# A change to a kernel

A Trainium2 kernel in Tile for eight cores. Each change is traced through the code before it is run; then its result is given, and at the end why.

## The inputs

From the reference program:

~~~python
D_MODEL = 1024
BATCH = 1
SEQ = 512
DEPTH = 1
ATTN_HEADS = 8
HEAD_DIM = 64
ATTN_WIDTH = ATTN_HEADS * HEAD_DIM
IDX_HEADS = 8
IDX_DIM = 64
TOPK_MAX = 256
Q_BLOCK = 128
POOL_WINDOWS = (2, 4, 8, 16)
POOL_GROUPS = len(POOL_WINDOWS)
POOL_WIDTH = D_MODEL - ATTN_WIDTH
POOL_GROUP_DIM = POOL_WIDTH // POOL_GROUPS
REL_BUCKETS = 32
REL_MAX_DIST = 128
N_GROUPS = 4
EXPERTS_PER_GROUP = 8
N_EXPERTS = N_GROUPS * EXPERTS_PER_GROUP
TOP_K_INNER = 2
D_EXPERT = 256
LN_EPS = 1e-5
DEEPNORM_ALPHA = (2 * DEPTH) ** 0.25
DEEPNORM_BETA = (8 * DEPTH) ** -0.25
Q_OFF = 0
K_OFF = Q_OFF + ATTN_WIDTH
V_OFF = K_OFF + ATTN_WIDTH
IQ_OFF = V_OFF + ATTN_WIDTH
IK_OFF = IQ_OFF + IDX_HEADS * IDX_DIM
IW_OFF = IK_OFF + IDX_DIM
P_OFF = IW_OFF + IDX_HEADS
IN_WIDTH = P_OFF + POOL_WIDTH
kernel_name = 'hybrid_dsa_pool_hmoe_deepnorm'
_drawn_inputs = setup_float32
def setup_float32(seed: int = 0) -> dict:
    key = jax.random.key(0)
    ks = jax.random.split(key, 17)
    nrm = lambda k, shape, s: jax.random.normal(k, shape, jnp.float32) * s
    col_scale = jnp.ones((IN_WIDTH,), jnp.float32).at[V_OFF:IQ_OFF].set(DEEPNORM_BETA)
    return {
        'x': nrm(ks[0], (BATCH, SEQ, D_MODEL), 1.0),
        'w_in': nrm(ks[1], (DEPTH, D_MODEL, IN_WIDTH), D_MODEL ** -0.5) * col_scale,
        'w_pool': nrm(ks[2], (DEPTH, POOL_GROUPS, POOL_GROUP_DIM, POOL_GROUP_DIM), POOL_GROUP_DIM ** -0.5),
        'pool_scale': 1.0 + nrm(ks[3], (DEPTH, POOL_WIDTH), 0.05),
        'w_out': nrm(ks[4], (DEPTH, D_MODEL, D_MODEL), D_MODEL ** -0.5) * DEEPNORM_BETA,
        'rel_bias': nrm(ks[5], (REL_BUCKETS, ATTN_HEADS), 0.5),
        'ln1_g': 1.0 + nrm(ks[6], (DEPTH, D_MODEL), 0.05),
        'ln1_b': nrm(ks[7], (DEPTH, D_MODEL), 0.02),
        'w_r1': nrm(ks[8], (DEPTH, D_MODEL, N_GROUPS), D_MODEL ** -0.5),
        'b_r1': nrm(ks[9], (DEPTH, N_GROUPS), 0.01),
        'w_r2': nrm(ks[10], (DEPTH, D_MODEL, N_EXPERTS), D_MODEL ** -0.5),
        'b_r2': nrm(ks[11], (DEPTH, N_EXPERTS), 0.01),
        'w_gate': nrm(ks[12], (DEPTH, N_EXPERTS, D_MODEL, D_EXPERT), D_MODEL ** -0.5),
        'w_up': nrm(ks[13], (DEPTH, N_EXPERTS, D_MODEL, D_EXPERT), D_MODEL ** -0.5),
        'w_down': nrm(ks[14], (DEPTH, N_EXPERTS, D_EXPERT, D_MODEL), D_EXPERT ** -0.5) * DEEPNORM_BETA,
        'ln2_g': 1.0 + nrm(ks[15], (DEPTH, D_MODEL), 0.05),
        'ln2_b': nrm(ks[16], (DEPTH, D_MODEL), 0.02),
    }
def setup_float32(seed=0):
    import zlib
    import numpy as np
    out = dict(_drawn_inputs(seed))
    spreads = {}
    factors = {'pool_scale': 3.225, 'rel_bias': 2.778, 'b_r1': 29.891, 'b_r2': 8.0, 'ln2_b': 2.861}
    for name, (base, spread) in spreads.items():
        noise = np.random.default_rng([zlib.crc32(name.encode()), seed]).standard_normal(out[name].shape)
        drawn = base * np.exp(spread * noise) if base else spread * noise
        out[name] = __import__('jax').numpy.asarray(drawn.astype(out[name].dtype))
    for name, factor in factors.items():
        out[name] = (out[name] * factor).astype(out[name].dtype)
    return out
def setup_inputs():
    return {k: jnp.asarray(v).astype(jnp.bfloat16) for k, v in setup_float32(0).items()}
~~~

## The kernel

This version passes the check below. Parts that the changes do not touch are left out, as marked.

~~~python
import math
from statistics import NormalDist
import ml_dtypes
import numpy as np
import concourse.bass as bass
from concourse import mybir
F = mybir.ActivationFunctionType
A = mybir.AluOpType
X = mybir.AxisListType.X
BF = mybir.dt.bfloat16
F32 = mybir.dt.float32
U32 = mybir.dt.uint32
I32 = mybir.dt.int32
ENG = mybir.EngineType
NEG = -1.0e30
LOW = -(2.0 ** 127)
ALPHA = 2.0 ** 0.25
EPS = 1e-5
GROUP = [list(range(8))]
CAP = 64
NIT = 4
def input_shard_spec():
    c = ("core_a", "core_b", "hbm")
    return {
        "x": (None, c, None),
        "w_gate": (None, c, None, None),
        "w_up": (None, c, None, None),
        "w_down": (None, c, None, None),
    }
def _rel_bucket(n):
    n = np.maximum(n, 0)
    nf = np.maximum(n, 1).astype(np.float32)
    large = 16 + (np.log(nf / np.float32(16)) / np.float32(math.log(8.0)) * np.float32(16)).astype(np.int32)
    large = np.minimum(large, 31)
    return np.where(n < 16, n, large)
def _consts():
# ... lines 37 to 45 left out
    iota = np.tile(np.arange(64, dtype=np.float32), (128, 1))
    strict -= 4096.0 * ident
    quad = np.tile(np.eye(32, dtype=np.float32), (4, 4)) / 1024.0
    cbf = np.concatenate([jrev, strict, quad], axis=1).astype(bf)
    thr = np.tile(np.arange(1, 9, dtype=np.float32) * CAP, (128, 1))
# ... lines 51 to 57 left out
    band = np.zeros((8, 128, 3, 128), np.float32)
# ... lines 59 to 86 left out
def kernel(tc, ins, outs):
    nc = tc.nc
    PE, V, S, G = nc.tensor, nc.vector, nc.scalar, nc.gpsimd
    id_np, cbf_np, cf_np, oh_np, band_np, caus_np, row_np = _consts()
    id_d = nc.inline_tensor(id_np, name="id_const")
    cbf_d = nc.inline_tensor(cbf_np, name="cbf_const")
    cf_d = nc.inline_tensor(cf_np, name="cf_const")
    oh_d = nc.inline_tensor(oh_np, name="oh_const")
    band_d = nc.inline_tensor(band_np, name="band_const")
    caus_d = nc.inline_tensor(caus_np, name="caus_const")
    row_d = nc.inline_tensor(row_np, name="row_const")
    tab_d = nc.dram_tensor("tab_scratch", [8, 1024], BF)
# ... lines 99 to 103 left out
        engines={ENG.PE, ENG.Activation, ENG.DVE, ENG.SP}
    ):
        def sb(name, shape, dt=BF, tag=None):
            return sp.tile(shape, dt, name=name, tag=tag or name)
        def ps(shape, dt=F32, tag="b"):
            return pp.tile(shape, dt, name="bank", tag=tag, bufs={"b": 3, "L": 4, "w": 1}[tag])
        wz = sb("wz", [128, 512])
        V.memset(wz[:], 0.0)
        p_warm = ps([128, 512], tag="w")
        def warm(n, w=256):
            for _ in range(n * 512 // w):
                PE.matmul(p_warm[:, 0:w], lhsT=wz[:, 0:128], rhs=wz[:, 0:w], start=True, stop=True)
# ... lines 116 to 122 left out
        cbf = sb("cbf", [128, 384])
# ... lines 124 to 131 left out
        band = sb("band", [128, 3, 128])
        bias = sb("bias", [128, 4, 512])
        w_o = sb("w_o", [128, 8, 1024])
        xr = sb("xr", [128, 512])
        wpl = sb("wpl", [64, 8, 128])
        pscale = sb("pscale", [128, 4])
# ... lines 138 to 144 left out
        def load(o, i, depth=3):
            d = nc.sync.dma_start(out=o, in_=i, allow_slow_non_contiguous=True)
            if len(loads) >= depth:
                tc.add_manual_dep(
                    d.ins, loads[-depth].ins.name,
                    mybir.DependencyInfo(mybir.DependencyClass.Sync, mybir.DependencyReason.DATA),
                    reason="bounded queue depth",
                )
            loads.append(d)
            return d
        V.memset(rbx[:], NEG)
        nc.sync.dma_start(out=xin[:], in_=xs_in[:, :])
        S.dma_start(out=idd[:], in_=id_d[:, :])
# ... lines 158 to 160 left out
        S.dma_start(out=ohc[:], in_=oh_d[:, :])
        S.dma_start(out=rbx[0:32, :], in_=ins["rel_bias"][:, :])
        S.preload_act_table(F.Exp)
        pid = nc.sync.partition_id()
# ... lines 165 to 182 left out
        onec = sb("onec", [128, 1], F32)
# ... lines 184 to 186 left out
        nhalf = sb("nhalf", [128, 1], F32)
# ... lines 188 to 219 left out
        ) as cc:
# ... lines 221 to 229 left out
            def iq_half(h):
                p_iq = ps([128, 2, 64], tag="L")
                for j in (2 * h, 2 * h + 1):
                    for k in range(8):
                        PE.matmul(p_iq[:, j - 2 * h, :], lhsT=w_iq[:, k, j * 128:(j + 1) * 128], rhs=xd[:, k, 0, :], start=(k == 0), stop=(k == 7))
                jj = slice(2 * h, 2 * h + 2)
                S.activation(iqblk[0:64, jj, 0:64], p_iq[0:64], F.Copy)
                V.tensor_copy(iqblk[64:128, jj, 64:128], p_iq[64:128])
# ... lines 238 to 251 left out
            for j in range(4):
                p_d = ps([128, 512], tag="L")
                PE.matmul(p_d[:], lhsT=iqblk[:, j, :], rhs=ikA[:], start=True, stop=True)
                if j % 2:
                    V.tensor_scalar(relu[:, j, :], p_d[:], 0.0, None, op0=A.max)
                else:
                    S.activation(relu[:, j, :], p_d[:], F.Relu)
            tab = sb("tab", [8, 1024])
            for hf in range(2):
                p_t = ps([8, 512])
                PE.matmul(p_t[:], lhsT=rbx[:], rhs=ohc[:, hf * 512:(hf + 1) * 512], start=True, stop=True)
                S.activation(tab[:, hf * 512:(hf + 1) * 512], p_t[:], F.Copy)
            S.dma_start(out=tab_d[:, :], in_=tab[:])
            off = 448 - pid * 64
            def toep(head0, nh, step):
                base = tab_d[head0:head0 + 1, bass.ds(off, 512)]
                return bass.AP(tensor=base.tensor, offset=base.offset, ap=[[1, 64], [step * 1024, nh], [1, 512]])
            wo_k = [4, 5, 6, 7, 0, 1, 2, 3]
            def wo_load(n):
                for _ in range(n):
                    k = wo_k.pop(0)
                    load(w_o[:, k, :], wout[:, k, :])
            wo_load(2)
            for a in range(2):
                load(bias[a * 64:(a + 1) * 64, :, :], toep(a, 4, 2))
            nc.sync.dma_start(out=cbf[:], in_=cbf_d[:, :])
            nc.sync.dma_start(out=band[:].rearrange("p a b -> p (a b)"), in_=band_d[bass.ds(pid, 1), :, :].rearrange("o p f -> (o p) f"))
            nc.sync.dma_start(out=wpl[:], in_=ins["w_pool"][0].rearrange("g (a c) d -> c (g a) d", a=2))
            nc.sync.dma_start(out=pscale[:], in_=ins["pool_scale"][0].rearrange("(g d) -> d g", d=128), allow_slow_non_contiguous=True)
            p_s = ps([128, 512])
            for j in range(4):
                PE.matmul(p_s[:], lhsT=wdiag[:, j, :], rhs=relu[:, j, :], start=(j == 0), stop=False, skip_group_check=True)
            st6 = sb("st6", [128, 6], F32)
            mv = sb("mv", [128, 2], F32)
            sig = sb("sig", [128, 1], F32)
            t = sb("t", [128, 1], F32)
            dn = sb("dn", [128, NIT], F32)
            V.bn_stats(st6[:], p_s[:])
            V.bn_aggr(mv[:], st6[:])
            G.tensor_tensor(sig[:], mv[:, 1:2], halfc[:], op=A.pow)
            G.tensor_scalar(pairm[:], dup, 1.0 / 1024.0, None, op0=A.mult)
            V.scalar_tensor_tensor(t[:], mv[:, 0:1], row[:, 0:1], row[:, 2:3], op0=A.mult, op1=A.add)
            cc.wait_inc(s_x, i2, acquire=[xA[:]])
            tok4 = (pidP % 2) * 256
            PE.matmul(p_s[:], lhsT=ident, rhs=caus[:], start=False, stop=True, skip_group_check=True)
            xb = sb("xb", [128, 512])
            S.activation(xb[:], p_s[:], F.Copy)
            p_k = ps([128, 256], tag="L")
            for k in range(8):
                PE.matmul(p_k[:], lhsT=wk[:, k, :], rhs=xA[:, k, bass.ds(tok4, 256)], start=(k == 0), stop=(k == 7))
            S.activation(ks[:], p_k[:], F.Copy)
            i3 = cc.remote_dma_broadcast_einops(kA[:], ks[:], remote_sem=s_k, repeat="R p f -> S p R f")
            p_q = ps([64, 512], tag="L")
            for k in range(8):
                PE.matmul(p_q[:], lhsT=wq[:, k, :], rhs=xA[:, k, :], start=(k == 0), stop=(k == 7))
            S.activation(qs[:], p_q[:], F.Copy, scale=0.125)
            i3q = cc.remote_dma_broadcast_einops(qA[:], qs[:], remote_sem=s_q, rearrange="R p (S f) -> S p R f")
            p_vu = ps([128, 4, 128])
            for tt in range(4):
                for k in range(8):
                    PE.matmul(p_vu[:, tt, :], lhsT=xA[:, k, tt * 128:(tt + 1) * 128], rhs=wvu[:, k, :, :].rearrange("p a f -> p (a f)"), start=(k == 0), stop=(k == 7))
            vs_done = S.activation(vs[:], p_vu[:, :, 0:64], F.Copy)
            S.activation(us[:], p_vu[:, :, 64:128], F.Copy)
            warm(3)
            i4 = cc.remote_dma_broadcast_einops(vA[:], vs[:].rearrange("p t f -> p (t f)"), remote_sem=s_v, repeat="R p f -> S p R f")
            def gated(d, gate):
                tc.add_manual_dep(
                    d.ins, gate.ins.name,
                    mybir.DependencyInfo(mybir.DependencyClass.Sync, mybir.DependencyReason.DATA),
                    reason="exchange first",
                )
            def gated_wo(n, gate):
                n0 = len(loads)
                wo_load(n)
                gated(loads[n0], gate)
            gated_wo(1, vs_done)
            junk = sb("junk", [128, 512])
            cnt = sb("cnt", [128, NIT + 1], F32)
            tm = sb("tm", [128, 1], F32)
            V.scalar_tensor_tensor(t[:], sig[:], row[:, 1:2], t[:], op0=A.mult, op1=A.add)
            V.tensor_scalar(dn[:], row[:, 4:4 + NIT], sig[:], None, op0=A.mult)
            for n in range(NIT):
                c = cnt[:, n:n + 1]
                V.tensor_scalar(junk[:], xb[:], t[:], 0.0, op0=A.is_ge, op1=A.add, accum_out=c)
                V.scalar_tensor_tensor(tm[:], dn[:, n:n + 1], -121.0, t[:], op0=A.mult, op1=A.add)
                V.scalar_tensor_tensor(t[:], c, dn[:, n:n + 1], tm[:], op0=A.mult, op1=A.add)
            ind = sb("ind", [128, 512], F32)
            m = sb("m", [128, 1], F32)
# ... lines 340 to 344 left out
            mb = sb("mb", [128, 512])
            bad = sb("bad", [128, 2], F32)
            V.tensor_scalar(ind[:], p_s[:], t[:], 0.0, op0=A.is_ge, op1=A.add, accum_out=c)
            V.scalar_tensor_tensor(y[:], ind[:], LOW, p_s[:], op0=A.mult, op1=A.add)
            V.tensor_tensor(m[:], row[:, 3:4], c, op=A.subtract)
            V.max(v8[:, 0:8], y[:])
            V.tensor_scalar(pen[:], row[:, 10:26], m[:], LOW, op0=A.is_ge, op1=A.mult)
            V.tensor_scalar(bad[:, 0:1], m[:], 16.5, None, op0=A.is_gt)
            V.scalar_tensor_tensor(v8b[:, 0:8], v8[:, 0:8], LOW / 2, pen[:, 0:8], op0=A.max, op1=A.add)
            V.scalar_tensor_tensor(bad[:, 1:2], m[:], -0.5, bad[:, 0:1], op0=A.is_lt, op1=A.add)
            V.match_replace(ind[:], v8b[:, 0:8], y[:], LOW)
            V.max(v8[:, 8:16], ind[:])
            V.scalar_tensor_tensor(v8b[:, 8:16], v8[:, 8:16], LOW / 2, pen[:, 8:16], op0=A.max, op1=A.add)
            V.match_replace(y[:], v8b[:, 8:16], ind[:], LOW)
            V.tensor_scalar(mb[:], y[:], -1.0e38, NEG, op0=A.is_gt, op1=A.mult)
            p_pl = ps([64, 4, 128])
            for o in range(4):
                PE.matmul(p_pl[:, o, :], lhsT=us[:, o, :], rhs=band[:, 0 if o == 0 else 1, :], start=True, stop=(o == 0))
                if o:
                    PE.matmul(p_pl[:, o, :], lhsT=us[:, o - 1, :], rhs=band[:, 2, :], start=False, stop=True)
            pls_done = S.activation(pls[:], p_pl[:].rearrange("p a b -> p (a b)"), F.Copy)
            p_fl = ps([1, 1])
            PE.matmul(p_fl[:], lhsT=bad[:, 1:2], rhs=onec[:], start=True, stop=True)
            fl = sb("fl", [1, 1], I32)
            S.activation(fl[:], p_fl[:], F.Copy)
            i5 = cc.remote_dma_broadcast_einops(plA[:], pls[:], remote_sem=s_pl, rearrange="R p (S f) -> S p R f")
            def small(o, i):
                nc.sync.dma_start(out=o, in_=i, allow_slow_non_contiguous=True)
            def spread(j, n):
                base = ins[n][0:1, :]
                if j < 2:
                    small(gb[:, j, :], bass.AP(tensor=base.tensor, offset=base.offset, ap=[[512, 2], [0, 64], [1, 512]]))
                else:
                    small(gq[:, j - 2, :], bass.AP(tensor=base.tensor, offset=base.offset, ap=[[256, 4], [0, 32], [1, 256]]))
            gated_wo(1, pls_done)
            small(cf[:], cf_d[:, :])
            small(br[:, 0:4], ins["b_r1"][:, :])
            small(br[:, 8:40], ins["b_r2"][:, :])
            wo_load(1)
            small(xr[0:64, :], xs_in[:, 0:512])
            wo_load(1)
            small(xr[64:128, :], xs_in[:, 512:1024])
            wo_load(1)
            spread(0, "ln1_g")
            wo_load(1)
            spread(1, "ln1_b")
            moe_loads = []
            for e in range(4):
                for m, n in ((0, "w_gate"), (1, "w_up")):
                    src = ins[n][0][e].rearrange("(k p) n -> p k n", p=128)
                    for h in range(2):
                        moe_loads.append((wgu[:, e, m, 4 * h:4 * h + 4], src[:, 4 * h:4 * h + 4]))
            for h in range(2):
                for e in range(4):
                    src = ins["w_down"][0][e].rearrange("(k p) n -> p k n", p=128)
                    moe_loads.append((wd[:, e, :, h * 512:(h + 1) * 512], src[:, :, h * 512:(h + 1) * 512]))
            def moe_load(n, gate=None):
                for _ in range(n):
                    d = load(*moe_loads.pop(0), depth=4)
                    if gate is not None:
                        gated(d, gate)
            moe_load(1)
            small(wr[:, :, 0:4], ins["w_r1"][0].rearrange("(k p) n -> p k n", p=128))
            moe_load(1)
            small(wr[:, :, 8:40], ins["w_r2"][0].rearrange("(k p) n -> p k n", p=128))
            moe_load(1)
            spread(2, "ln2_g")
            moe_load(1)
            spread(3, "ln2_b")
            moe_load(4)
            p_l = [ps([128, 512], tag="L") for _ in range(4)]
            for j in range(4):
                PE.matmul(p_l[j][:], lhsT=jrev, rhs=bias[:, j, :], start=True, stop=False, skip_group_check=True)
            cc.wait_inc(s_k, i3, acquire=[kA[:]])
            cc.wait_inc(s_q, i3q, acquire=[qA[:]])
            for a in range(2):
                pr = slice(a * 64, a * 64 + 64)
                S.activation(qblk[pr, :, a * 64:a * 64 + 64], qA[:].rearrange("p (j a) f -> p a j f", a=2)[:, a], F.Copy)
            for j in range(4):
                PE.matmul(p_l[j][:], lhsT=qblk[:, j, :], rhs=kA[:, 2 * j:2 * j + 2, :].rearrange("p t f -> p (t f)"), start=False, stop=True, skip_group_check=True)
            cc.wait_inc(s_v, i4, acquire=[vA[:]])
            cc.wait_inc(s_pl, i5, acquire=[plA[:]])
        catT = sb("catT", [128, 8, 64])
        fv = nc.values_load(fl[0:1, 0:1], engines=(ENG.DVE,), min_val=0, max_val=128)
        with tc.If(fv > 0):
            m8 = sb("m8", [128, 8], F32)
            V.tensor_copy(y[:], p_s[:])
            with tc.tile_critical(name="topk"):
                with V.Fori(0, 16):
                    V.max(m8[:], y[:])
                    V.match_replace(y[:], m8[:], y[:], LOW)
            V.tensor_scalar(mb[:], y[:], -1.0e38, NEG, op0=A.is_gt, op1=A.mult)
        lg = sb("lg", [128, 4, 512], F32)
        P = sb("P", [128, 4, 512])
# ... lines 439 to 442 left out
        PT = sb("PT", [128, 4, 4, 128])
        def soft1(j):
            V.tensor_tensor_reduce(lg[:, j, :], p_l[j][:], mb[:], -1.0, 3.0e38, A.add, A.min, nmax[:, j:j + 1])
            S.activation(P[:, j, :], lg[:, j, :], F.Exp, scale=-1.0, bias=nmax[:, j:j + 1], accum_out=den[:, j:j + 1])
        def soft2(j):
            V.reciprocal(rden[:, j:j + 1], den[:, j:j + 1])
            V.tensor_scalar(dg[:, j, :], ident, rden[:, j:j + 1], None, op0=A.mult)
        def trans(j):
            p_t = ps([128, 4, 128], tag="L")
            for tt in range(4):
                PE.matmul(p_t[:, tt, :], lhsT=P[:, j, tt * 128:(tt + 1) * 128], rhs=dg[:, j, :], start=True, stop=True)
            return p_t
        def evac(j, p_t, dve):
            if dve:
                V.tensor_copy(PT[:, j], p_t[:])
            else:
                S.activation(PT[:, j], p_t[:], F.Copy)
        def pv(j):
            p_av = ps([128, 64])
            for a in range(2):
                h = 2 * j + a
                for tt in range(4):
                    PE.matmul(p_av[a * 64:a * 64 + 64, :], lhsT=vA[:, h, tt * 64:(tt + 1) * 64], rhs=PT[:, j, tt, a * 64:a * 64 + 64], start=(tt == 0), stop=(tt == 3), skip_group_check=True)
            return p_av
        def cat(j, p_av):
            V.tensor_copy(catT[:, j, :], p_av[:])
        def oproj(j):
            for hf in range(2):
                PE.matmul(p_o[hf * 64:hf * 64 + 64, :], lhsT=catT[:, j, :], rhs=w_o[:, j, hf * 512:(hf + 1) * 512], start=False, stop=(j == 3), skip_group_check=True)
        soft1(0)
        soft1(1)
        warm(3)
        p_m = ps([128, 4, 64])
        pscf = sb("pscf", [128, 4], F32)
        S.activation(pscf[:], pscale[:], F.Copy)
        for g in range(4):
            for a in range(2):
                PE.matmul(p_m[:, g, :], lhsT=wpl[:, 2 * g + a, :], rhs=plA[:, 2 * g + a, :], start=(a == 0), stop=(a == 1))
        for g in range(4):
            S.activation(catT[:, 4 + g, :], p_m[:, g, :], F.Copy, scale=pscf[:, g:g + 1])
        soft1(2)
        soft2(0)
        warm(3)
        p0 = trans(0)
        warm(1)
        soft1(3)
        soft2(1)
        evac(0, p0, True)
        p1 = trans(1)
        p_o = ps([128, 512])
        for n, k in enumerate((4, 5, 6, 7)):
            for hf in range(2):
                PE.matmul(p_o[hf * 64:hf * 64 + 64, :], lhsT=catT[:, k, :], rhs=w_o[:, k, hf * 512:(hf + 1) * 512], start=(n == 0), stop=False, skip_group_check=True)
        a0 = pv(0)
        soft2(2)
        cat(0, a0)
        evac(1, p1, True)
        p2 = trans(2)
        oproj(0)
        warm(1)
        a1 = pv(1)
        evac(2, p2, False)
        soft2(3)
        cat(1, a1)
        p3 = trans(3)
        oproj(1)
        warm(1)
        a2 = pv(2)
        evac(3, p3, False)
        cat(2, a2)
        oproj(2)
        warm(1)
        a3 = pv(3)
        cat(3, a3)
        oproj(3)
        def ln_a(res, parts, w, mat, nm, wn=0):
            yy = sb("yy" + nm, [128, w], F32)
            sq = sb("sq" + nm, [128, w])
            n = len(parts)
            st = sb("st" + nm, [128, 2 * n], F32)
            p_st = ps([128, 2])
            warm(wn)
            PE.matmul(p_st[:], lhsT=onesf[:], rhs=epsr[:], start=True, stop=False)
            for h, p_y in enumerate(parts):
                hs = slice(h * w // n, (h + 1) * w // n)
                V.scalar_tensor_tensor(yy[:, hs], res[:, hs], ALPHA, p_y, op0=A.mult, op1=A.add, accum_out=st[:, 2 * h:2 * h + 1])
                S.activation(sq[:, hs], yy[:, hs], F.Square, accum_out=st[:, 2 * h + 1:2 * h + 2])
                PE.matmul(p_st[:], lhsT=mat, rhs=st[:, 2 * h:2 * h + 2], start=False, stop=(h == n - 1))
            return yy, p_st
        def ln_b(yy, p_st, w, g, nm):
            mv = sb("lmv" + nm, [128, 2], F32)
            nv = sb("nv" + nm, [128, 1], F32)
            rs = sb("rs" + nm, [128, 1], F32)
            u1 = sb("u1" + nm, [128, w], F32)
            V.tensor_copy(mv[:], p_st[:])
            V.scalar_tensor_tensor(nv[:], mv[:, 0:1], mv[:, 0:1], mv[:, 1:2], op0=A.mult, op1=A.subtract, reverse1=True)
            G.tensor_tensor(rs[:], nv[:], nhalf[:], op=A.pow)
            V.scalar_tensor_tensor(u1[:], yy[:], mv[:, 0:1], g, op0=A.subtract, op1=A.mult)
            return rs, u1
        def ln_c(rs, u1, b, o):
            return V.scalar_tensor_tensor(o, u1[:], rs[:], b, op0=A.mult, op1=A.add)
        hb = sb("hb", [128, 512])
        yy, p_st = ln_a(xr[:], [p_o[:, 0:256], p_o[:, 256:512]], 512, pairm[:], "1", 2)
        warm(7)
        rs, u1 = ln_b(yy, p_st, 512, gb[:, 0, :], "1")
        hb_done = ln_c(rs, u1, gb[:, 1, :], hb[:])
        moe_load(2, hb_done)
        hA = sb("hA", [128, 4, 1024])
        cA = sb("cA", [128, 4, 4])
        recv = sb("recv", [128, 2, 8, 256], tag="xA")
        oA = sb("oA", [128, 2, 8, 256], tag="w_iq")
        yp = sb("yp", [128, 4, 1024], tag="w_o")
        with tc.collective(replica_groups=GROUP, shared_outs=[hA[:], cA[:], recv[:], oA[:]], sems=7) as cc:
            s_h0, s_h1, s_c, s_y0, s_y1, s_o0, s_o1 = cc.sems
            s_y, s_o = (s_y0, s_y1), (s_o0, s_o1)
            j0 = cc.remote_dma_broadcast_einops(hA[:, :, 0:512], hb[0:64, :], remote_sem=s_h0, repeat="R (t i) f -> S (R i) t f", sizes=dict(t=4, i=16))
            j1 = cc.remote_dma_broadcast_einops(hA[:, :, 512:1024], hb[64:128, :], remote_sem=s_h1, repeat="R (t i) f -> S (R i) t f", sizes=dict(t=4, i=16))
            hT = sb("hT", [128, 2, 4, 64])
            p_h = ps([128, 4, 128], BF)
            for k in range(4):
                PE.transpose(p_h[:, k, :], hb[:, k * 128:(k + 1) * 128], ident)
            V.tensor_copy(hT[:].rearrange("p h c t -> p c h t"), p_h[:].rearrange("p c (h t) -> p c h t", h=2))
            p_r = ps([64, 40])
            PE.matmul(p_r[:], lhsT=ones[0:1, 0:64], rhs=br[:], start=True, stop=False)
            for k in range(8):
                PE.matmul(p_r[:], lhsT=hT[:, k // 4, k % 4, :], rhs=wr[:, k, :], start=False, stop=(k == 7))
            warm(10)
            gm = sb("gm", [64, 8], F32)
            gi = sb("gi", [64, 8], U32)
            V.max_with_indices(gm[:], gi[:], p_r[:, 0:8])
            gif = sb("gif", [64, 1], F32)
            V.tensor_copy(gif[:], gi[:, 0:1])
            gpen = sb("gpen", [64, 4], F32)
            V.tensor_scalar(gpen[:], row[0:64, 10:14], gif[:], NEG, op0=A.not_equal, op1=A.mult)
            lsel = sb("lsel", [64, 32], F32)
            V.tensor_tensor(lsel[:].rearrange("p (g e) -> p g e", g=4), p_r[:, 8:40].rearrange("p (g e) -> p g e", g=4), gpen[:].unsqueeze(2).to_broadcast([64, 4, 8]), op=A.add)
            em = sb("em", [64, 8], F32)
            V.max(em[:], lsel[:])
            nem = sb("nem", [64, 1], F32)
            V.tensor_scalar(nem[:], em[:, 0:1], -1.0, None, op0=A.mult)
            V.tensor_copy(top2[:, 0:2], em[:, 0:2])
            ngm = sb("ngm", [64, 1], F32)
            V.tensor_scalar(ngm[:], gm[:, 0:1], -1.0, None, op0=A.mult)
            E = sb("E", [64, 32], F32)
            S.activation(E[:], lsel[:], F.Exp, bias=nem[:])
            eg = sb("eg", [64, 4], F32)
            seg = sb("seg", [64, 1], F32)
            S.activation(eg[:], p_r[:, 0:4], F.Exp, bias=ngm[:], accum_out=seg[:])
            S.preload_act_table(F.Silu)
            mrk = sb("mrk", [64, 32], F32)
# ... lines 593 to 602 left out
            j2 = cc.remote_dma_broadcast_einops(cA[:], cmb[:], remote_sem=s_c, rearrange="R (t i) (S e) -> S (R i) t e", sizes=dict(t=4, i=16, e=4))
            cc.wait_inc(s_h0, j0, acquire=[hA[:, :, 0:512]])
            cc.wait_inc(s_h1, j1, acquire=[hA[:, :, 512:1024]])
            cc.wait_inc(s_c, j2, acquire=[cA[:]])
            msk = sb("msk", [128, 4, 4])
# ... lines 608 to 617 left out
            nxf = sb("nxf", [1, 1], F32)
            nxi = sb("nxi", [1, 1], I32)
            D = sb("D", [128, 4, 4, CAP])
            xg = sb("xg", [128, 8, 4 * CAP])
            wsl = sb("wsl", [128, 2], F32)
            DT = sb("DT", [128, 2, 4, 128])
            ys = sb("ys", [128, 2, 1024])
            sg = [sb("sg%d" % e, [128, 2, CAP], F32) for e in range(4)]
            aT = [sb("aT%d" % e, [128, 2, CAP]) for e in range(4)]
            yx = sb("yx", [128, 4, 1024], tag="lg")
            for tt in range(4):
                V.tensor_tensor(D[:, tt], iota.unsqueeze(1).to_broadcast([128, 4, CAP]), p_c[:, tt, :].unsqueeze(2).to_broadcast([128, 4, CAP]), op=A.is_equal)
            V.tensor_reduce(mx[:], p_c[0:1, 4, :], axis=X, op=A.max)
            V.tensor_scalar(nj[:], thr[0:1, :], mx[:], 0.0, op0=A.is_lt, op1=A.add, accum_out=nxf[:])
            V.tensor_scalar(nxf[:], nxf[:], 4.0, None, op0=A.mult)
            V.tensor_copy(nxi[:], nxf[:])
            V.tensor_copy(posf[:], p_c[:, 0:4, :])
            def gather(kk, act):
                p_g = ps([128, 2, 4 * CAP], tag="L")
                for b in range(2):
                    k = kk * 2 + b
                    for tt in range(4):
                        PE.matmul(p_g[:, b, :], lhsT=hA[:, tt, k * 128:(k + 1) * 128], rhs=D[:, tt].rearrange("p e c -> p (e c)"), start=(tt == 0), stop=(tt == 3))
                if act:
                    S.activation(xg[:, kk * 2:kk * 2 + 2, :], p_g[:], F.Copy)
                else:
                    V.tensor_copy(xg[:, kk * 2:kk * 2 + 2, :], p_g[:])
            gather(0, True)
            gather(1, True)
            nx = nc.values_load(nxi[0:1, 0:1], engines=(ENG.PE, ENG.Activation, ENG.DVE, ENG.Pool, ENG.SP), min_val=0, max_val=32)
            D2 = sb("D2", [128, 4, CAP])
            Dw = sb("Dw", [128, 4, CAP])
            xr2 = sb("xr2", [CAP, 1024], tag="plA")
            xg2 = sb("xg2", [128, 8, CAP], tag="kA")
            DT2 = sb("DT2", [CAP, 4, 128], tag="P")
            ys2 = sb("ys2", [CAP, 1024], tag="relu")
            sg2 = sb("sg2", [CAP, 256], F32)
            ar2 = sb("ar2", [CAP, 256])
            aT2 = sb("aT2", [128, 2, CAP])
            with tc.If(nx > 0):
                V.memset(yx[:], 0.0)
                with tc.For_i(0, nx) as i:
                    e = i % 4
                    pe = posf[:, :, bass.ds(e, 1)]
                    V.tensor_scalar(pe, pe, -float(CAP), None, op0=A.add)
                    V.tensor_tensor(D2[:], iota.unsqueeze(1).to_broadcast([128, 4, CAP]), pe.to_broadcast([128, 4, CAP]), op=A.is_equal)
                    V.tensor_tensor(Dw[:], D2[:], cA[:, :, bass.ds(e, 1)].to_broadcast([128, 4, CAP]), op=A.mult)
                    for hf in range(2):
                        p_g = ps([CAP, 512], tag="L")
                        for tt in range(4):
                            PE.matmul(p_g[:], lhsT=D2[:, tt, :], rhs=hA[:, tt, hf * 512:(hf + 1) * 512], start=(tt == 0), stop=(tt == 3))
                        V.tensor_copy(xr2[:, hf * 512:(hf + 1) * 512], p_g[:])
# ... lines 670 to 673 left out
                    p_f = ps([CAP, 2, 256], tag="L")
# ... lines 675 to 687 left out
                    for hf in range(2):
# ... lines 689 to 693 left out
                        for tt in range(4):
                            p_y = ps([128, 512], tag="L")
                            PE.matmul(p_y[:], lhsT=DT2[:, tt, :], rhs=ys2[:, hs], start=True, stop=True)
                            V.tensor_tensor(yx[:, tt, hs], p_y[:], yx[:, tt, hs], op=A.add)
            def gate_up(e):
                p_f = ps([128, 2, 2, CAP], tag="L")
                for mm in range(2):
                    for f in range(2):
                        for k in range(8):
                            PE.matmul(p_f[:, mm, f, :], lhsT=wgu[:, e, mm, k, f * 128:(f + 1) * 128], rhs=xg[:, k, e * CAP:(e + 1) * CAP], start=(k == 0), stop=(k == 7))
                S.activation(sg[e][:], p_f[:, 0], F.Silu)
                V.tensor_tensor(aT[e][:], sg[e][:], p_f[:, 1], op=A.mult)
            def down():
                for hf in range(2):
                    for pr in range(2):
                        p_y = ps([128, 512])
                        for a in range(2):
                            e = pr * 2 + a
                            for f in range(2):
                                PE.matmul(p_y[a * 64:a * 64 + 64, :], lhsT=aT[e][:, f, :], rhs=wd[:, e, f, hf * 512:(hf + 1) * 512], start=(f == 0), stop=(f == 1), skip_group_check=True)
                        if pr:
                            V.tensor_scalar(ys[:, pr, hf * 512:(hf + 1) * 512], p_y[:], wsl[:, pr:pr + 1], None, op0=A.mult)
                        else:
                            S.activation(ys[:, pr, hf * 512:(hf + 1) * 512], p_y[:], F.Copy, scale=wsl[:, pr:pr + 1])
            def combine(tts):
                for hf in range(2):
                    for tt in tts:
                        p_y = ps([128, 512], tag="L")
                        for pr in range(2):
                            PE.matmul(p_y[:], lhsT=DT[:, pr, tt, :], rhs=ys[:, pr, hf * 512:(hf + 1) * 512], start=(pr == 0), stop=(pr == 1))
                        o = yp[:, tt, hf * 512:(hf + 1) * 512]
                        if tt % 2:
                            V.tensor_copy(o, p_y[:])
                        else:
                            S.activation(o, p_y[:], F.Copy)
            gather(2, False)
            gather(3, True)
            gate_up(0)
            gate_up(1)
            p_w = ps([128, 2, 4])
            for pr in range(2):
                for tt in range(4):
                    PE.matmul(p_w[:, pr, :], lhsT=D[:, tt, 2 * pr:2 * pr + 2, :].rearrange("p e c -> p (e c)"), rhs=cA[:, tt, :], start=(tt == 0), stop=(tt == 3))
            for pr in range(2):
                for a in range(2):
                    S.activation(wsl[a * 64:a * 64 + 64, pr:pr + 1], p_w[a * 64:a * 64 + 64, pr, 2 * pr + a:2 * pr + a + 1], F.Copy)
            gate_up(2)
            for pr in range(2):
                p_t = ps([128, 4, 128], BF)
                for tt in range(4):
                    PE.transpose(p_t[:, tt, :], D[:, tt, 2 * pr:2 * pr + 2, :].rearrange("p e c -> p (e c)"), ident)
                V.tensor_copy(DT[:, pr], p_t[:])
            gate_up(3)
            down()
            incs = [[], []]
            for half in range(2):
                tp = slice(2 * half, 2 * half + 2)
                combine((2 * half, 2 * half + 1))
                with tc.If(nx > 0):
                    V.tensor_tensor(yp[:, tp], yp[:, tp], yx[:, tp], op=A.add)
                for cq in range(4):
                    incs[half].append(cc.remote_dma_broadcast_einops(
                        recv[cq * 32:cq * 32 + 32, half], yp[:, tp, cq * 256:cq * 256 + 256], remote_sem=s_y[half],
                        rearrange="R (S i) t f -> S (t i) R f", sizes=dict(t=2, i=16)))
                cc.wait_inc(s_y[half], sum(incs[half]), acquire=[recv[:, half]])
            ob = sb("ob", [128, 2, 256])
            hbq = sb("hbq", [128, 2, 256])
            S.activation(quadm[:], cbf[:, 256:384], F.Copy)
            for half in range(2):
                p_q = ps([128, 256])
                for cq in range(4):
                    h0 = (cq // 2) * 64 + half * 32
                    PE.matmul(p_q[cq * 32:cq * 32 + 32, :], lhsT=ident[:, h0:h0 + 32], rhs=hb[:, (cq % 2) * 256:(cq % 2) * 256 + 256], start=True, stop=True, skip_group_check=True, tile_position=(0, cq * 32))
                S.activation(hbq[:, half], p_q[:], F.Copy)
            warm(3)
            lna = []
            lnb = []
# ... lines 771 to 777 left out
            def send_o(half):
                ln_c(*lnb[half], gq[:, 1, :], ob[:, half])
                jo = cc.remote_dma_broadcast_einops(oA[:, half], ob[:, half], remote_sem=s_o[half], repeat="R p f -> S p R f")
                cc.wait_inc(s_o[half], jo, acquire=[oA[:, half]])
# ... lines 782 to 789 left out
~~~

## The check

Each version is built for the chip and then run in the instruction-level simulator with its race detector on. The run must end, and the outputs must be finite and agree with the reference within bounds. A version can fail by a data race, a semaphore race, a deadlock, NaN or inf, wrong values, a read of memory that it has not written, or a refusal by the build. The simulator fills memory that was never written with NaN and refuses most reads of bytes that still belong to an earlier tile. Tile gives a tile its slot at its first write; tiles of one tag take their slots in the order in which the code first writes them, while other ready work may be reordered; a deadlock over slots is found when the kernel is built.

## Change 1, to the kernel above

~~~diff
--- before.py
+++ after.py
@@ -271,13 +271,13 @@
                 for _ in range(n):
                     k = wo_k.pop(0)
                     load(w_o[:, k, :], wout[:, k, :])
-            wo_load(2)
+            wo_load(1)
+            load(band[:].rearrange("p a b -> p (a b)"), band_d[bass.ds(pid, 1), :, :].rearrange("o p f -> (o p) f"))
+            load(wpl[:], ins["w_pool"][0].rearrange("g (a c) d -> c (g a) d", a=2))
+            load(pscale[:], ins["pool_scale"][0].rearrange("(g d) -> d g", d=128))
             for a in range(2):
                 load(bias[a * 64:(a + 1) * 64, :, :], toep(a, 4, 2))
-            nc.sync.dma_start(out=cbf[:], in_=cbf_d[:, :])
-            nc.sync.dma_start(out=band[:].rearrange("p a b -> p (a b)"), in_=band_d[bass.ds(pid, 1), :, :].rearrange("o p f -> (o p) f"))
-            nc.sync.dma_start(out=wpl[:], in_=ins["w_pool"][0].rearrange("g (a c) d -> c (g a) d", a=2))
-            nc.sync.dma_start(out=pscale[:], in_=ins["pool_scale"][0].rearrange("(g d) -> d g", d=128), allow_slow_non_contiguous=True)
+            load(cbf[:], cbf_d[:, :])
             p_s = ps([128, 512])
             for j in range(4):
                 PE.matmul(p_s[:], lhsT=wdiag[:, j, :], rhs=relu[:, j, :], start=(j == 0), stop=False, skip_group_check=True)
@@ -324,7 +324,6 @@
                 n0 = len(loads)
                 wo_load(n)
                 gated(loads[n0], gate)
-            gated_wo(1, vs_done)
             junk = sb("junk", [128, 512])
             cnt = sb("cnt", [128, NIT + 1], F32)
             tm = sb("tm", [128, 1], F32)
@@ -352,10 +351,15 @@
             V.tensor_scalar(bad[:, 0:1], m[:], 16.5, None, op0=A.is_gt)
             V.scalar_tensor_tensor(v8b[:, 0:8], v8[:, 0:8], LOW / 2, pen[:, 0:8], op0=A.max, op1=A.add)
             V.scalar_tensor_tensor(bad[:, 1:2], m[:], -0.5, bad[:, 0:1], op0=A.is_lt, op1=A.add)
+            p_fl = ps([1, 1])
+            PE.matmul(p_fl[:], lhsT=bad[:, 1:2], rhs=onec[:], start=True, stop=True)
+            fl = sb("fl", [1, 1], I32)
+            S.activation(fl[:], p_fl[:], F.Copy)
             V.match_replace(ind[:], v8b[:, 0:8], y[:], LOW)
             V.max(v8[:, 8:16], ind[:])
             V.scalar_tensor_tensor(v8b[:, 8:16], v8[:, 8:16], LOW / 2, pen[:, 8:16], op0=A.max, op1=A.add)
             V.match_replace(y[:], v8b[:, 8:16], ind[:], LOW)
+            fv = nc.values_load(fl[0:1, 0:1], engines=(ENG.DVE,), min_val=0, max_val=128)
             V.tensor_scalar(mb[:], y[:], -1.0e38, NEG, op0=A.is_gt, op1=A.mult)
             p_pl = ps([64, 4, 128])
             for o in range(4):
@@ -363,10 +367,6 @@
                 if o:
                     PE.matmul(p_pl[:, o, :], lhsT=us[:, o - 1, :], rhs=band[:, 2, :], start=False, stop=True)
             pls_done = S.activation(pls[:], p_pl[:].rearrange("p a b -> p (a b)"), F.Copy)
-            p_fl = ps([1, 1])
-            PE.matmul(p_fl[:], lhsT=bad[:, 1:2], rhs=onec[:], start=True, stop=True)
-            fl = sb("fl", [1, 1], I32)
-            S.activation(fl[:], p_fl[:], F.Copy)
             i5 = cc.remote_dma_broadcast_einops(plA[:], pls[:], remote_sem=s_pl, rearrange="R p (S f) -> S p R f")
             def small(o, i):
                 nc.sync.dma_start(out=o, in_=i, allow_slow_non_contiguous=True)
@@ -376,7 +376,7 @@
                     small(gb[:, j, :], bass.AP(tensor=base.tensor, offset=base.offset, ap=[[512, 2], [0, 64], [1, 512]]))
                 else:
                     small(gq[:, j - 2, :], bass.AP(tensor=base.tensor, offset=base.offset, ap=[[256, 4], [0, 32], [1, 256]]))
-            gated_wo(1, pls_done)
+            gated_wo(2, pls_done)
             small(cf[:], cf_d[:, :])
             small(br[:, 0:4], ins["b_r1"][:, :])
             small(br[:, 8:40], ins["b_r2"][:, :])
@@ -425,7 +425,6 @@
             cc.wait_inc(s_v, i4, acquire=[vA[:]])
             cc.wait_inc(s_pl, i5, acquire=[plA[:]])
         catT = sb("catT", [128, 8, 64])
-        fv = nc.values_load(fl[0:1, 0:1], engines=(ENG.DVE,), min_val=0, max_val=128)
         with tc.If(fv > 0):
             m8 = sb("m8", [128, 8], F32)
             V.tensor_copy(y[:], p_s[:])
@@ -469,9 +468,7 @@
         def oproj(j):
             for hf in range(2):
                 PE.matmul(p_o[hf * 64:hf * 64 + 64, :], lhsT=catT[:, j, :], rhs=w_o[:, j, hf * 512:(hf + 1) * 512], start=False, stop=(j == 3), skip_group_check=True)
-        soft1(0)
-        soft1(1)
-        warm(3)
+        warm(2)
         p_m = ps([128, 4, 64])
         pscf = sb("pscf", [128, 4], F32)
         S.activation(pscf[:], pscale[:], F.Copy)
@@ -480,40 +477,38 @@
                 PE.matmul(p_m[:, g, :], lhsT=wpl[:, 2 * g + a, :], rhs=plA[:, 2 * g + a, :], start=(a == 0), stop=(a == 1))
         for g in range(4):
             S.activation(catT[:, 4 + g, :], p_m[:, g, :], F.Copy, scale=pscf[:, g:g + 1])
-        soft1(2)
-        soft2(0)
-        warm(3)
-        p0 = trans(0)
-        warm(1)
-        soft1(3)
-        soft2(1)
-        evac(0, p0, True)
-        p1 = trans(1)
         p_o = ps([128, 512])
         for n, k in enumerate((4, 5, 6, 7)):
             for hf in range(2):
                 PE.matmul(p_o[hf * 64:hf * 64 + 64, :], lhsT=catT[:, k, :], rhs=w_o[:, k, hf * 512:(hf + 1) * 512], start=(n == 0), stop=False, skip_group_check=True)
+        soft1(0)
+        soft1(1)
+        soft1(2)
+        soft2(0)
+        t0 = trans(0)
+        soft1(3)
+        S.preload_act_table(F.Sqrt)
+        soft2(1)
+        t1 = trans(1)
+        evac(0, t0, True)
+        evac(1, t1, False)
         a0 = pv(0)
         soft2(2)
+        t2 = trans(2)
+        soft2(3)
+        t3 = trans(3)
         cat(0, a0)
-        evac(1, p1, True)
-        p2 = trans(2)
+        evac(2, t2, True)
+        evac(3, t3, False)
+        a1 = pv(1)
+        cat(1, a1)
         oproj(0)
-        warm(1)
-        a1 = pv(1)
-        evac(2, p2, False)
-        soft2(3)
-        cat(1, a1)
-        p3 = trans(3)
+        a2 = pv(2)
+        cat(2, a2)
         oproj(1)
-        warm(1)
-        a2 = pv(2)
-        evac(3, p3, False)
-        cat(2, a2)
-        oproj(2)
-        warm(1)
         a3 = pv(3)
         cat(3, a3)
+        oproj(2)
         oproj(3)
         def ln_a(res, parts, w, mat, nm, wn=0):
             yy = sb("yy" + nm, [128, w], F32)
@@ -531,22 +526,23 @@
             return yy, p_st
         def ln_b(yy, p_st, w, g, nm):
             mv = sb("lmv" + nm, [128, 2], F32)
-            nv = sb("nv" + nm, [128, 1], F32)
-            rs = sb("rs" + nm, [128, 1], F32)
+            ssq = sb("ssq" + nm, [128, 1], F32)
+            sd = sb("sd" + nm, [128, 1], F32)
             u1 = sb("u1" + nm, [128, w], F32)
             V.tensor_copy(mv[:], p_st[:])
-            V.scalar_tensor_tensor(nv[:], mv[:, 0:1], mv[:, 0:1], mv[:, 1:2], op0=A.mult, op1=A.subtract, reverse1=True)
-            G.tensor_tensor(rs[:], nv[:], nhalf[:], op=A.pow)
+            S.activation(ssq[:], p_st[:, 0:1], F.Square)
+            S.activation(sd[:], ssq[:], F.Sqrt, scale=-1.0, bias=mv[:, 1:2])
             V.scalar_tensor_tensor(u1[:], yy[:], mv[:, 0:1], g, op0=A.subtract, op1=A.mult)
-            return rs, u1
-        def ln_c(rs, u1, b, o):
-            return V.scalar_tensor_tensor(o, u1[:], rs[:], b, op0=A.mult, op1=A.add)
+            return sd, u1
+        def ln_c(sd, u1, b, o):
+            return V.scalar_tensor_tensor(o, u1[:], sd[:], b, op0=A.divide, op1=A.add)
         hb = sb("hb", [128, 512])
         yy, p_st = ln_a(xr[:], [p_o[:, 0:256], p_o[:, 256:512]], 512, pairm[:], "1", 2)
         warm(7)
         rs, u1 = ln_b(yy, p_st, 512, gb[:, 0, :], "1")
+        S.preload_act_table(F.Exp)
         hb_done = ln_c(rs, u1, gb[:, 1, :], hb[:])
-        moe_load(2, hb_done)
+        moe_load(1, hb_done)
         hA = sb("hA", [128, 4, 1024])
         cA = sb("cA", [128, 4, 4])
         recv = sb("recv", [128, 2, 8, 256], tag="xA")
@@ -566,7 +562,7 @@
             PE.matmul(p_r[:], lhsT=ones[0:1, 0:64], rhs=br[:], start=True, stop=False)
             for k in range(8):
                 PE.matmul(p_r[:], lhsT=hT[:, k // 4, k % 4, :], rhs=wr[:, k, :], start=False, stop=(k == 7))
-            warm(10)
+            warm(14)
             gm = sb("gm", [64, 8], F32)
             gi = sb("gi", [64, 8], U32)
             V.max_with_indices(gm[:], gi[:], p_r[:, 0:8])
@@ -632,18 +628,19 @@
             V.tensor_scalar(nxf[:], nxf[:], 4.0, None, op0=A.mult)
             V.tensor_copy(nxi[:], nxf[:])
             V.tensor_copy(posf[:], p_c[:, 0:4, :])
-            def gather(kk, act):
-                p_g = ps([128, 2, 4 * CAP], tag="L")
-                for b in range(2):
-                    k = kk * 2 + b
-                    for tt in range(4):
-                        PE.matmul(p_g[:, b, :], lhsT=hA[:, tt, k * 128:(k + 1) * 128], rhs=D[:, tt].rearrange("p e c -> p (e c)"), start=(tt == 0), stop=(tt == 3))
-                if act:
-                    S.activation(xg[:, kk * 2:kk * 2 + 2, :], p_g[:], F.Copy)
-                else:
-                    V.tensor_copy(xg[:, kk * 2:kk * 2 + 2, :], p_g[:])
-            gather(0, True)
-            gather(1, True)
+            def gather(kks, acts):
+                p_gs = [ps([128, 2, 4 * CAP], tag="L") for _ in kks]
+                for tt in range(4):
+                    for kk, p_g in zip(kks, p_gs):
+                        for b in range(2):
+                            k = kk * 2 + b
+                            PE.matmul(p_g[:, b, :], lhsT=hA[:, tt, k * 128:(k + 1) * 128], rhs=D[:, tt].rearrange("p e c -> p (e c)"), start=(tt == 0 and b == 0), stop=(tt == 3), skip_group_check=True)
+                for kk, p_g, act in zip(kks, p_gs, acts):
+                    if act:
+                        S.activation(xg[:, kk * 2:kk * 2 + 2, :], p_g[:], F.Copy)
+                    else:
+                        V.tensor_copy(xg[:, kk * 2:kk * 2 + 2, :], p_g[:])
+            gather((0, 1), (True, True))
             nx = nc.values_load(nxi[0:1, 0:1], engines=(ENG.PE, ENG.Activation, ENG.DVE, ENG.Pool, ENG.SP), min_val=0, max_val=32)
             D2 = sb("D2", [128, 4, CAP])
             Dw = sb("Dw", [128, 4, CAP])
@@ -726,10 +723,7 @@
                             V.tensor_copy(o, p_y[:])
                         else:
                             S.activation(o, p_y[:], F.Copy)
-            gather(2, False)
-            gather(3, True)
-            gate_up(0)
-            gate_up(1)
+            gather((2, 3), (False, True))
             p_w = ps([128, 2, 4])
             for pr in range(2):
                 for tt in range(4):
@@ -737,13 +731,13 @@
             for pr in range(2):
                 for a in range(2):
                     S.activation(wsl[a * 64:a * 64 + 64, pr:pr + 1], p_w[a * 64:a * 64 + 64, pr, 2 * pr + a:2 * pr + a + 1], F.Copy)
-            gate_up(2)
             for pr in range(2):
                 p_t = ps([128, 4, 128], BF)
                 for tt in range(4):
                     PE.transpose(p_t[:, tt, :], D[:, tt, 2 * pr:2 * pr + 2, :].rearrange("p e c -> p (e c)"), ident)
                 V.tensor_copy(DT[:, pr], p_t[:])
-            gate_up(3)
+            for e in range(4):
+                gate_up(e)
             down()
             incs = [[], []]
             for half in range(2):
@@ -758,6 +752,7 @@
                 cc.wait_inc(s_y[half], sum(incs[half]), acquire=[recv[:, half]])
             ob = sb("ob", [128, 2, 256])
             hbq = sb("hbq", [128, 2, 256])
+            S.preload_act_table(F.Sqrt)
             S.activation(quadm[:], cbf[:, 256:384], F.Copy)
             for half in range(2):
                 p_q = ps([128, 256])
~~~

### Trace

1. Hunks in order.
 - Prologue loads: `wo_load(2)` becomes `wo_load(1)`; `band`, `wpl`, `pscale` and `cbf` move from plain `dma_start` to `load` (bounded depth 3).
 - `gated_wo(1, vs_done)` is removed.
 - The `p_fl` / `fl` block moves up (tag "b"), and `fv = nc.values_load(...)` moves from after the collective into the top-k code.
 - `gated_wo(1, pls_done)` becomes `gated_wo(2, pls_done)`.
 - The attention tail is reordered: `p_m` and `p_o` come first, then soft/trans/pv. Tags "L" and "b" are touched.
 - `ln_b` / `ln_c`: GpSimd pow is replaced by ScalarE Square and Sqrt, then a divide.
 - `moe_load(2, hb_done)` becomes 1, and `warm(10)` becomes 14.
 - `gather` fills two "L" banks at a time with one start flag per bank.
 - All four `gate_up` calls now stand after `p_w` and `DT`. Three `preload_act_table` calls are added.

2. Do the loads of `w_o` still cover all eight k slices? The list is `wo_k = [4, 5, 6, 7, 0, 1, 2, 3]`, and each trip pops one entry.
 - Before: `wo_load(2)` gives 4 and 5, `gated_wo(1, vs_done)` gives 6, `gated_wo(1, pls_done)` gives 7. The four `wo_load(1)` between the `small` loads (after `br[:, 8:40]`, after `xr[0:64]`, after `xr[64:128]`, after `spread(0, ...)`) give 0, 1, 2 and 3. The sum is 8 and the list is empty.
 - After: `wo_load(1)` gives 4, `gated_wo(2, pls_done)` gives 5 and 6, and the four unchanged single loads give 7, 0, 1 and 2. The sum is 7, and `[3]` remains.
 - Could an unprinted line load the eighth? The old version had already popped all eight in printed lines, and one more `wo_k.pop(0)` on an empty list would raise. The hunk offsets (0, -1, +4, 0, 0, -1) leave no room for another edit.
 So nothing writes `w_o[:, 3, :]`.

3. Who reads it? `oproj(3)` runs `rhs=w_o[:, j, hf * 512:(hf + 1) * 512]` with j = 3 for hf = 0 and 1, that is `w_o[:, 3, 0:1024]` on 128 partitions, accumulated into `p_o`. The loop over `(4, 5, 6, 7)` reads slices that are loaded, as do `oproj(0)` to `oproj(2)`. The other tile of tag "w_o" is `yp`, written only much later in `combine`, so no earlier tile of that tag left values there. The read is unconditional, outside any `tc.If`. The two matmuls take never-written bytes, which the simulator holds as NaN, and `p_o` goes on into `ln_a`, `hb` and every output.

4. Are the gated loads free of a cycle? `pls_done` waits on `p_pl`, which needs `band` and `us`. `band` is now in `loads`, issued on SP before the gated slices, and its bounded-depth edges point back to older loads only. `loads[n0]` is slice 5, and slice 6 follows it on the same queue. All edges point backwards.

5. Does the early `fv` deadlock DVE? DVE waits for `fl`, which ScalarE copies from `p_fl`, which PE computes from `bad[:, 1:2]` and `onec`. `bad` is written by DVE instructions standing before `values_load`. Tag "b" has three slots: `p_s` holds one, `p_vu` another until `us`, and the third was freed by a `p_t` copied to `tab`. `p_fl` does not need a later DVE instruction. The value is consumed at `tc.If(fv > 0)` on the same engine.

6. PSUM slots in the attention tail. "L" has four: `p_l[0..3]` fill them. `trans(0)` takes one after `soft1(0)` has read `p_l[0]`, and `trans(1)` after `soft1(1)`. `trans(2)` and `trans(3)` come after `soft1(2)` and `soft1(3)`, both already in program order. "b": `p_s` is last read inside the If, `p_m` is evacuated by four activations, `p_o` stays live, and `a0` to `a3` each have a `cat` in order. `cat(0, a0)` precedes `pv(1)`, so the remaining slots circulate. No waiting ring forms.

7. Does the new `gather` clear a sibling's sum? `p_g` is [128, 2, 256] fp32, 2048 bytes, one bank. At tt = 0, b = 0 the start flag clears the bank's bits; at tt = 0, b = 1 there is no start, so the columns 256 to 511 have clear bits and are overwritten. At tt = 1 to 3 both halves accumulate. The Trainium skill on PSUM states that `first_mm` clears bits over the bank, and that a flagless matmul overwrites where the bit is clear. The two tiles lie in different banks, so neither clears the other. The order b = 0 before b = 1 follows from one engine writing them, whose writes land in issue order.

8. The norm arithmetic: `ssq` is mean squared, and `sd = sqrt(-ssq + mv[:, 1:2])` with the second moment including `epsr`'s term. `ln_c` divides by `sd[:]`, a [128, 1] fp32 pointer. `mv` is written by the DVE copy before the ScalarE read, with Tile placing the wait; both engines reading the `p_st` bank are serialised by Tile. `rs, u1 = ln_b(...)` still unpacks two values. The preloads do not change arithmetic: the Trainium skill's ScalarE page says the back end places a load before every activation that needs one.

9. The expert loads: `moe_loads` has 16 + 8 = 24 entries. Printed calls pop 8 + 2 = 10 before and 9 after. The remaining pops are in lines left out, so whether one expert slice is lost too is undecided. `gate_up` moving later adds no new operand; it still reads `xg` after both gathers.

10. Ranking. The missing slice 3 of `w_o` is certain on every schedule and is met at `oproj(3)`, before the norm and the expert stage where step 9's doubt lies. No earlier build refusal, race or slot cycle appeared. The forecast is a failure through a read of memory that was never written. NaN in the outputs is the same fault's later face and the likeliest alternative report.

Verdict before the run: it reads memory that it has not written, or goes out of bounds (chance of passing: 3 in 100).

### Result

The version read memory that it had not written, or went out of bounds.

~~~text
concourse.bass_interp.WorkerFailure: Worker process crashed during simulation: 1 (exit code 1), 2 (exit code 1), 5 (exit code 1), 6 (exit code 1), 7 (exit code 1), 8 (exit code 1)
Worker 1 raised RuntimeError: Attempt to read data for sbuf tensor w_o_148 (id: 22) accessed memory that's uninitialized
(The other workers' errors are in this exception's `raised`, and on stderr.)
~~~

## Trying a fix

Steps 2 and 3: worker 1's `w_o_148` is `w_o`, whose slice 3 stays in `wo_k`. `gated_wo(3, pls_done)` supplies the eighth pop and keeps the early loads. `moe_load(1, hb_done)` likely strands `wd[:, 3, :, 512:1024]` likewise; its old count 2 is restored.

~~~diff
--- before.py
+++ after.py
@@ -377,5 +377,5 @@
                 else:
                     small(gq[:, j - 2, :], bass.AP(tensor=base.tensor, offset=base.offset, ap=[[256, 4], [0, 32], [1, 256]]))
-            gated_wo(2, pls_done)
+            gated_wo(3, pls_done)
             small(cf[:], cf_d[:, :])
             small(br[:, 0:4], ins["b_r1"][:, :])
@@ -543,5 +543,5 @@
         S.preload_act_table(F.Exp)
         hb_done = ln_c(rs, u1, gb[:, 1, :], hb[:])
-        moe_load(1, hb_done)
+        moe_load(2, hb_done)
         hA = sb("hA", [128, 4, 1024])
         cA = sb("cA", [128, 4, 4])
~~~

The pops of `wo_k` become 1 + 3 + 4 = 8, so all slices are written before `oproj` reads them. The count of `moe_loads` is again that of the passing kernel, so no pop can exceed the list. The added edges all point to older loads, and no tile is added. What remains is a fault hidden behind the first read, in the square-root norm, the divide or the shared-bank `gather`; each looks sound, so a pass is likely. Chance of passing: 83 in 100.

The patched version stopped with an error in the simulator.

~~~text
concourse.bass_interp.WorkerFailure: Worker process crashed during simulation: 1 (exit code 1), 3 (exit code 1), 4 (exit code 1), 5 (exit code 1), 6 (exit code 1), 7 (exit code 1), 8 (exit code 1)
Worker 1 raised NotImplementedError: DVE TensorScalarPtr wait:S[Activation_88]>=31 out=[dt.bfloat16@hb_661_set:[[512, 128], [1, 512]]] in=[dt.float32@u11_694_set:[[512, 128], [1, 512]], dt.float32@sd1_693_set:[[1, 128], [1, 1]], dt.bfloat16@gb_154_set+512:[[1024, 128], [1, 512]]] op0=AluOpType.divide reverse0=False op1=AluOpType.add reverse1=False apply_transpose=False is_tensor_scalar_addr=False is_scalar_tensor_tensor=True is_tensor_tensor_scan=False negate_second_output=False  update:S[DVE_88]++1 layer=timed_kernel: divide has no VectorE implementation on trn2 (neuron-cc rejects it); use Gp [cut]
(The other workers' errors are in this exception's `raised`, and on stderr.)
~~~

### A second try, on top of the first

The first fault is gone: worker 1 now gets past `oproj(3)` to the first norm, and a fault shows that the missing load hid. The message's instruction writes `hb_661` from `u11_694`, the [128, 1] `sd1_693` and `gb_154`, with op0 `divide` and op1 `add`. That is `ln_c` at `hb_done`, where the change put `A.divide` in place of `A.mult`. The message, cut after "use Gp", says that divide has no VectorE implementation on trn2 and that neuron-cc rejects it; step 8 checked only the arithmetic. A repair can give VectorE a factor it can multiply by. `V.reciprocal`, which `soft2` already uses, turns the [128, 1] `sd` into 1/`sd` inside `ln_b`. Both norms are mended there, ScalarE's `Sqrt` stays, and GpSimd stays out. No other printed line divides.

~~~diff
--- before.py
+++ after.py
@@ -534,7 +534,9 @@
             S.activation(sd[:], ssq[:], F.Sqrt, scale=-1.0, bias=mv[:, 1:2])
             V.scalar_tensor_tensor(u1[:], yy[:], mv[:, 0:1], g, op0=A.subtract, op1=A.mult)
-            return sd, u1
-        def ln_c(sd, u1, b, o):
-            return V.scalar_tensor_tensor(o, u1[:], sd[:], b, op0=A.divide, op1=A.add)
+            rs = sb("rs" + nm, [128, 1], F32)
+            V.reciprocal(rs[:], sd[:])
+            return rs, u1
+        def ln_c(rs, u1, b, o):
+            return V.scalar_tensor_tensor(o, u1[:], rs[:], b, op0=A.mult, op1=A.add)
         hb = sb("hb", [128, 512])
         yy, p_st = ln_a(xr[:], [p_o[:, 0:256], p_o[:, 256:512]], 512, pairm[:], "1", 2)
~~~

The multiply by `rs` is the passing kernel's own form of `ln_c`, and `rs` is positive and finite because the second moment carries the epsilon term. Tile places the wait from ScalarE's `sd` to the reciprocal. The new tile costs 4 bytes per partition for each norm name, before padding, which replaces the removed `nv` or `rs`. The stages after `hb` have not run in this version, so the shared-bank `gather` or the second norm may still hide a fault; this is the main doubt. Chance of passing: 86 in 100.

The patched version passed the check.

The run confirms both cures: the eighth pop of `wo_k` and the reciprocal with a multiply, in the simulator only, not run on a chip. The `divide` that the first forecast counted among parts that "looks sound" was not. The `moe_load(2, hb_done)` hunk guessed at left-out pops, and the hunk gives up that part of the change. `ln_c` was another place for the reciprocal. Two statements of the tries need correction. The edges that the first try adds do not all point to older loads: the restored expert load also waits for `hb_done`, which does not depend on it. The second try's `rs` replaces no tile of the change, since `ssq` and `sd` had already taken the places of `nv` and `rs`; it is one [128, 1] tile more for each norm name.

## Why change 1 failed

The runs showed two faults in the change. For the first, the deciding rule comes from the check: a matmul's read of SBUF bytes never written is refused. The count comes from the code. Before the change, 2 + 1 + 1 gated and early pops and four single loads emptied the list of eight. Nothing ties the number of pops to the slices that `oproj` reads, so a lost pop builds without complaint.

For the second, the rule comes from the first try's run: the ALU operation `divide` has no VectorE implementation on trn2. The old `ln_c` kept to `A.mult` by an `rs` that GpSimd's `pow` had already made a reciprocal square root. The change replaced that by a square root, so the reciprocal was still owed, and `A.divide` asked VectorE for it through an operation that VectorE does not have there; `V.reciprocal` does the same work on that engine.

On a chip, the missing weights would leave whatever bytes lay there in `p_o`'s sum, and neuron-cc would refuse the divide (not run on a chip).

The trace in hindsight. The forecast was right about the first failure: steps 2 and 3 decided it, and their counts hold, seven pops against eight slices with an unconditional reader. It was incomplete. Step 8 checked what the divide computes and how its operand is passed, but not whether VectorE has the operation; a look at each new op and its engine would have raised the question.

Step 9's doubt rested on left-out lines and no printed run settles it, since the patched version restored the old count. Step 8's statement about `epsr`'s term rested on left-out lines too. Both messages come from simulation, so the check's build had accepted the version each time.

To carry over. When a change moves or drops calls that pop slices from a shared load list, add up all pops against the list's length and name the slice left over, then look for its reader. When it swaps an ALU operation, ask whether that engine has it, apart from whether the arithmetic is right.
